# A change to a kernel

A Trainium2 kernel in raw Bass for eight cores. Each change is traced through the code before it is run; then its result is given, and at the end why.

## The inputs

From the reference program:

~~~python
D_MODEL = 2048
BATCH = 1
SEQ = 512
DEPTH = 1
N_HEADS_A = 8
HEAD_DIM_A = 128
D_A = N_HEADS_A * HEAD_DIM_A
MOBA_BLOCK = 256
MOBA_TOPK = 3
Q_CHUNK = 32
N_BUCKETS = 32
MAX_DISTANCE = 128
N_HEADS_B = 8
QK_DIM_B = 128
V_DIM_B = 128
D_B_QK = N_HEADS_B * QK_DIM_B
D_B = N_HEADS_B * V_DIM_B
RET_CHUNK = 128
ROT_BASE = 10000.0
D_PLE = 256
EPS = 1e-6
SPLIT_SIZES = (D_A, D_A, D_A, D_A, D_B_QK, D_B_QK, D_B, D_B, D_MODEL, D_MODEL)
D_IN = sum(SPLIT_SIZES)
kernel_name = 'hybrid_moba_retention_gated_block'
_drawn_inputs = setup_inputs
def setup_inputs(seed: int = 0) -> dict:
    key = jax.random.key(seed)
    ks = jax.random.split(key, 13)
    f32 = jnp.float32
    nrm = lambda k, shape, s: jax.random.normal(k, shape, f32) * s
    return {
        'x': nrm(ks[0], (BATCH, SEQ, D_MODEL), 1.0),
        'p': nrm(ks[1], (DEPTH, BATCH, SEQ, D_PLE), 1.0),
        'g_mix': 1.0 + nrm(ks[2], (DEPTH, D_MODEL), 0.02),
        'w_in': nrm(ks[3], (DEPTH, D_MODEL, D_IN), D_MODEL ** -0.5),
        'w_a': nrm(ks[4], (DEPTH, D_A, D_MODEL), D_A ** -0.5),
        'w_b': nrm(ks[5], (DEPTH, D_B, D_MODEL), D_B ** -0.5),
        'w_out': nrm(ks[6], (DEPTH, D_MODEL, D_MODEL), D_MODEL ** -0.5),
        'g_ple': 1.0 + nrm(ks[7], (DEPTH, D_MODEL), 0.02),
        'w_ple_gate': nrm(ks[8], (DEPTH, D_MODEL, D_MODEL), D_MODEL ** -0.5),
        'w_ple_proj': nrm(ks[9], (DEPTH, D_PLE, D_MODEL), D_PLE ** -0.5),
        'rel_bias': nrm(ks[10], (N_BUCKETS, N_HEADS_A), 0.5),
        'g_final': 1.0 + nrm(ks[11], (D_MODEL,), 0.02),
    }
def setup_inputs(seed=0):
    import zlib
    import numpy as np
    out = dict(_drawn_inputs(seed))
    spreads = {}
    factors = {'g_mix': 4.705, 'g_ple': 8.0, 'rel_bias': 3.112, 'g_final': 2.905}
    for name, (base, spread) in spreads.items():
        noise = np.random.default_rng([zlib.crc32(name.encode()), seed]).standard_normal(out[name].shape)
        drawn = base * np.exp(spread * noise) if base else spread * noise
        out[name] = __import__('jax').numpy.asarray(drawn.astype(out[name].dtype))
    for name, factor in factors.items():
        out[name] = (out[name] * factor).astype(out[name].dtype)
    return out
~~~

## The kernel

This version passes the check below. Parts that the changes do not touch are left out, as marked.

~~~python
from contextlib import ExitStack
import numpy as np
import concourse.bass as bass
from concourse import mybir
CORES = 8
P = 128
S, D = 512, 2048
NH, DH = 8, 128
D_A = NH * DH
D_PLE = 256
EPS = 1e-6
BUCKETS, MAX_DISTANCE = 32, 128
BLOCK = 256
ROT_BASE = 10000.0
MASK = -1.0e30
BIG = 1.0e38
KT = D // P
TT = S // P
OWN = S // CORES
PER = OWN // TT
CH = 512
STEP = 2 * CH
PAIRS = NH // 2
CHUNKS = KT // 2
REV = S + PER
WIDTH = [(TT - kt) * P for kt in range(TT)]
SEEN = [sum(WIDTH[:kt]) for kt in range(TT + 1)]
F32, F32R = mybir.dt.float32, mybir.dt.float32r
ACT = mybir.ActivationFunctionType
ALU = mybir.AluOpType
AX = mybir.AxisListType
COPY = ACT.Copy
SCALE = float(DH) ** -0.5
UNITS = [("q_b", "h", KT), ("q_a", "h", KT), ("z_b", "h", KT), ("z_a", "h", KT), ("g_b0", "h", KT), ("g_b1", "h", KT),
# ... lines 35 to 37 left out
UNIT = {name: i for i, (name, *_) in enumerate(UNITS)}
ACC = {"q_b": 4, "q_a": 5, "z_b": 4, "z_a": 5, "g_b0": 4, "g_b1": 4, "g_a0": 4, "g_a1": 4, "ple0": 4, "ple1": 4, "b0": 4,
       "b1": 5, "a0": 0, "a1": 2, "out0": 4, "out1": 5, "gate0": 0, "gate1": 3}
TURN_BANK, SCORE_BANK, FOLD_BANK, MEAN_BANK = 6, 7, 5, 2
Y_BANK = 7, 1
RING = 9
HIS = 3
CTX_RING = 4
BEHIND = 2
X_SLOTS, EXTRA_SLOTS = 16, 4
LONG = {"own_turn": 1.5, "own": 0.87, "keys": 5.6, "fold": 1.2, "scores_a": 3.85, "ctx": 2.0, "val": 0.9,
        "unit_turn": 0.65, "scores_b": 1.0, "turn_b": 0.6, "turn_a": 0.55, "x_rms": 2.0, "y_turn": 0.6}
DRAWN_OUT, DRAWN_OUT_END = 1.06, 180.0
BLOCK_LONG = 1.53
BLOCKS = "own", "keys", "fold", "val", "xT", "xn"
LEAD = 4.0
SPLIT_AHEAD = 4
BLOCK_AHEAD = 3
SOFT = (0.0, 3.0, 0.8, 2.4), (3.0, 3.0, 0.8, 2.4), (5.6, 2.4, 0.8, 2.0), (7.6, 2.0, 0.8, 2.0)
KEPT = 6
class Plan:
    def __init__(self):
        self.entries, self.due = [], []
        self.pe, self.dma, self.s = 9.0, 3.0, 0
        self.own = []
        self.hold, self.keep = False, 0
    def emit(self, kind, *rest):
        if kind in BLOCKS:
            self.entries.append((kind, self.s) + rest)
            self.s += 1
            self.dma += BLOCK_LONG
        else:
            self.entries.append((kind,) + rest)
        self.pe += LONG.get(kind, 0.0) * (DRAWN_OUT if self.pe < DRAWN_OUT_END else 1.0)
    def flush(self, everything=False):
        while self.due and (everything or self.due[0][0] <= self.pe):
            _, (entry, *later) = self.due.pop(0)
            self.emit(*entry)
            if later:
                self.chain(*later)
    def chain(self, first, *later):
        delay, *entry = first
        self.due.append((self.pe + delay, (entry,) + later))
        self.due.sort(key=lambda d: d[0])
    def job(self, delay, *entry):
        self.chain((delay,) + entry)
    def step(self, kind, *rest, behind=()):
        self.emit(kind, *rest)
        for entry in behind:
            self.emit(*entry)
        self.hold = False
        self.flush()
    def split(self, *block):
        at, passed = len(self.entries), 0
        while at and self.entries[at - 1][0] not in ("keys", "x_square", "split") and passed < SPLIT_AHEAD:
            at -= 1
            passed += self.entries[at][0] in BLOCKS
        self.entries.insert(at, ("split",) + block)
    def want(self, *names):
        for name in names:
            self.own += [(UNIT[name], k) for k in range(UNITS[UNIT[name]][2])]
    def own_step(self):
        u, k = self.own.pop(0)
        self.emit("own", u, k)
        name, _, steps = UNITS[u]
        if k == steps - 1:
            self.hold = True
            self.emit("unit_out", u)
            if name[:2] == "q_" or name[0] == "a" or name[:3] == "out":
                self.chain((1.4, "unit_turn", u), (0.0, "unit_in", u))
            if name[:4] == "gate":
                self.job(1.0, "unit_in", u)
        self.flush()
    def fill(self, most=99, least=0):
        n = 0
        while len(self.own) > self.keep and n < most and (n < least or (not self.hold and self.dma + BLOCK_LONG <= self.pe - LEAD)):
            self.own_step()
            n += 1
def make_plan():
    plan = Plan()
    step, job, fill = plan.step, plan.job, plan.fill
    plan.emit("load", "gains")
    plan.want("q_b", "q_a", "z_b", "z_a", "g_b0", "g_b1", "g_a0", "g_a1", "ple0", "ple1")
    for k in range(CHUNKS):
        plan.split("xT", k)
        plan.split("keys", 0, k)
        plan.emit("xT", k)
        step("keys", 0, k, behind=[("x_square", k)])
        if k == 0:
            for name in ("eyes", "x_tok"):
                plan.emit("load", name)
            plan.dma += 1.6
            job(0.0, "own_scale")
            plan.emit("own_turn")
            job(0.0, "own_rms")
        if k == 3:
            plan.emit("load", "bias")
            plan.emit("load", "turn")
            plan.dma += 2.0
            job(0.0, "bias_row")
        if k == 5:
            plan.emit("load", "gap")
            plan.dma += 0.8
            plan.chain(*[(4.0, "decay_made", pair) for pair in range(PAIRS)])
        if k:
            fill()
# ... lines 144 to 164 left out
    def context(n):
        step("ctx", n)
        plan.emit("ctx_out", n)
    def fold(ft):
        step("fold", ft)
        plan.emit("fold_in", ft)
    values = []
    def value():
        if values:
            step("val", values.pop(0))
    def scores(c):
        plan.emit("xn", c)
        step("scores_a", c)
        plan.emit("split", "xn", c)
# ... lines 179 to 181 left out
        fold(2 * c + 1)
        fill(least=1)
        if c:
            scores(c - 1)
    fill(least=2)
    scores(CHUNKS - 1)
    for b in range(TT):
        soft, exp, norm, turn = SOFT[b]
        plan.chain((soft, "soft", b), (exp, "exp", b), (norm, "norm", b), (turn, "turn_a", b), (0.0, "p_a", b))
    for j in range(CHUNKS + BEHIND):
        while values:
            fill(most=2)
            value()
# ... lines 195 to 198 left out
            plan.want("b0", "b1")
            plan.keep = KEPT
        if j < CHUNKS:
            values += [2 * j, 2 * j + 1]
        if j >= BEHIND:
            if j == BEHIND:
                assert ("p_a", TT - 1) in plan.entries
            values += [KT + 2 * (j - BEHIND), KT + 2 * (j - BEHIND) + 1]
        for n in values:
            context(n)
    fill()
    while values:
        value()
# ... lines 212 to 214 left out
    plan.flush(everything=True)
# ... lines 216 to 220 left out
        plan.own = [(u, k) for half in range(2) for u in pair for k in range(half * KT // 2, (half + 1) * KT // 2)]
# ... lines 222 to 226 left out
    plan.flush(everything=True)
    plan.emit("finish")
    return plan.entries
def queue_order(plan):
    order = []
    for e in plan:
        if e[0] in BLOCKS or e[0] == "load":
            at, passed = len(order), 0
            while e[0] in ("xT", "keys") and at and order[at - 1][0] == "own" and passed < BLOCK_AHEAD:
                at, passed = at - 1, passed + 1
            order.insert(at, e)
    return order
PLAN = make_plan()
QUEUE = queue_order(PLAN)
STREAM = [e for e in PLAN if e[0] in BLOCKS]
WEIGHTS = [e for e in STREAM if e[0] not in ("xT", "xn")]
W_OF = {(e[0],) + e[2:]: w for w, e in enumerate(WEIGHTS)}
S_OF = {(e[0],) + e[2:]: e[1] for e in STREAM}
CTX_OF = {e[1]: i for i, e in enumerate(e for e in PLAN if e[0] == "ctx")}
SPLIT_OF = {e[1:]: n for n, e in enumerate(e for e in PLAN if e[0] == "split")}
RING_SLOT = X_SLOTS
HI_SLOT = RING_SLOT + RING
EXTRA_SLOT = HI_SLOT + HIS
SLOTS = EXTRA_SLOT + EXTRA_SLOTS
def share_slots():
    lands, highs = {}, {}
    free = [(RING_SLOT + i, None) for i in range(RING)]
    high = [(HI_SLOT + i, None) for i in range(HIS)]
    queue = [e[1] for e in QUEUE if e[0] in BLOCKS]
    def give():
        while free and queue:
            lands[queue.pop(0)] = free.pop(0)
    splits_left = 2 * CHUNKS
    for e in PLAN:
        give()
        if e[0] == "split" and S_OF[e[1:]] not in lands:
            raise ValueError(f"{e} comes before a slot for its block")
        if e[0] == "split" and e[1] == "keys":
            highs[S_OF[e[1:]]] = high.pop(0)
            splits_left -= 1
        if e[0] in ("own", "fold", "val", "keys"):
            former = "step", W_OF[(e[0],) + e[2:]]
            free.append((lands[e[1]][0], former))
            if e[0] == "keys":
                (high if len(high) < splits_left else free).append((highs[e[1]][0], former))
        elif e[0] == "split" and e[1] in ("xT", "xn"):
            free.append((lands[S_OF[e[1:]]][0], (e[1], e[2])))
        elif e[0] == "scores_a" and e[1] == CHUNKS - 1:
            free += [(EXTRA_SLOT + i, ("scores_a", e[1])) for i in range(EXTRA_SLOTS)]
        elif e[0] == "ctx" and e[1] >= KT and e[1] % 2:
            i = (e[1] - KT) // 2
            free += [(i, ("ctx", e[1])), (CHUNKS + i, ("ctx", e[1]))]
    give()
    return lands, highs
LANDS, HIGHS = share_slots()
LANDINGS = {s: 1 + sum(LANDS[t][0] == LANDS[s][0] for t in before) for before, s in
            ((order[:i], s) for order in [[e[1] for e in QUEUE if e[0] in BLOCKS]] for i, s in enumerate(order))}
def own_positions(core):
    i, tile = np.arange(OWN) // TT, np.arange(OWN) % TT
    return P * (TT - 1 - tile) + PER * core + PER - 1 - i
def shape_constants(core):
# ... lines 288 to 303 left out
    gap = np.tile(np.where(diff >= 0, diff, BIG).astype(f), (2, 1))
    log_gamma = np.repeat(np.log(gamma).astype(f).reshape(PAIRS, 2).T, OWN, axis=0)
    eye, own = np.eye(P, dtype=f), np.eye(OWN, dtype=f)
    turn = np.stack([cos, sin], axis=1)
    eyes = np.concatenate([eye, np.tile(own, (2, 2)), log_gamma], axis=1)
# ... lines 309 to 311 left out
def hybrid_block(nc, w_stream, x_t, x_n, x_tok, p_own, gains, g_final, rel_bias, c_onehot, c_mask, c_turn, c_turn_own,
                 c_gap, c_eyes, c_halves, out):
    bias_row = nc.dram_tensor("bias_row", [NH, REV], F32)
    top = [(nc.sbuf_base + 31) // 32 * 32]
    def place(name, shape, dt=F32):
        offset = top[0]
        top[0] += (4 * int(np.prod(shape[1:])) + 31) // 32 * 32
        assert top[0] <= nc.sbuf_usable_end, (name, top[0], nc.sbuf_usable_end)
        return nc.alloc_sbuf_tensor_at(name, shape, dt, offset=offset), offset
    def overlay(base, size):
        used = [0]
        def put(name, shape, dt=F32):
            offset = base + used[0]
            used[0] += 4 * int(np.prod(shape[1:]))
            assert used[0] <= size, (name, used[0], size)
            return nc.alloc_sbuf_tensor_at(name, shape, dt, offset=offset)
        return put
    KIB = 1024
    xT_hi, x_at = place("xT_hi", [P, KT, S], F32R)
    xT_lo, _ = place("xT_lo", [P, KT, S], F32R)
    over_x = overlay(x_at, 64 * KIB)
    xn_hi, xn_lo = over_x("xn_hi", [P, KT, TT, P], F32R), over_x("xn_lo", [P, KT, TT, P], F32R)
    place("ring", [P, RING + HIS, STEP])
    qk_hi, qk_at = place("qk_hi", [P, 2, 2, CH], F32R)
    qk_lo, _ = place("qk_lo", [P, 2, 2, CH], F32R)
    x_sq = overlay(qk_at, 16 * KIB)("x_sq", [P, 3, STEP])
    over_slots, over_raw = overlay(x_at, 4 * STEP * SLOTS), overlay(x_at, 4 * STEP * SLOTS)
    slots = [over_slots(f"slot{i}", [P, STEP], F32R) for i in range(SLOTS)]
    raw = [over_raw(f"raw{i}", [P, STEP]) for i in range(SLOTS)]
    k_rot, k_at = place("k_rot", [P, 4, S])
    k_swap, _ = place("k_swap", [P, 4, S])
    turn_sb, _ = place("turn_sb", [P, 2, S])
    cos_sb, sin_sb = turn_sb[:, 0, :], turn_sb[:, 1, :]
    over_k = overlay(k_at, 20 * KIB)
    pA_hi, pA_lo = over_k("pA_hi", [P, SEEN[TT]], F32R), over_k("pA_lo", [P, SEEN[TT]], F32R)
    pB_hi, pB_at = place("pB_hi", [P, SEEN[TT]], F32R)
    pB_lo, _ = place("pB_lo", [P, SEEN[TT]], F32R)
    over_bias = overlay(pB_at, 10 * KIB)
    onehot, mask_row = over_bias("onehot", [BUCKETS, REV]), over_bias("mask_row", [NH, REV])
    bias_vec, rel_sb = over_bias("bias_vec", [NH, REV]), over_bias("rel_sb", [BUCKETS, NH])
    decay, decay_at = place("decay", [P, PAIRS, S])
    probs_a = overlay(decay_at, 8 * KIB)("probs_a", [P, SEEN[TT]])
    table, _ = place("table", [P, S])
    ctx_sb, _ = place("ctx_sb", [P, CTX_RING, CH])
    h, _ = place("h", [P, KT, OWN])
    x_row, _ = place("x_row", [P, 2, CH])
    t_ga, _ = place("t_ga", [P, 2, CH])
    t_gb, _ = place("t_gb", [P, 2, CH])
    ple, _ = place("ple", [P, 2, CH])
    z_a, _ = place("z_a", [P, CH])
    z_b, _ = place("z_b", [P, CH])
    q_a, _ = place("q_a", [P, NH, OWN])
    q_b, _ = place("q_b", [P, NH, OWN])
    y_a, y_a_at = place("y_a", [P, NH, OWN])
    q_swap = overlay(y_a_at, 2 * KIB)("q_swap", [P, NH, OWN])
    y_b, _ = place("y_b", [P, NH, OWN])
    nat, _ = place("nat", [P, 2, CH])
    probs, probs_at = place("probs", [P, S])
    y_row = overlay(probs_at, 2 * KIB)("y_row", [P, CH])
    gap = overlay(probs_at, 2 * KIB)("gap", [P, S])
    inv_x, _ = place("inv_x", [P, S])
    over_tail = overlay(k_at, 20 * KIB)
    m_f, x1_f = over_tail("m_f", [P, KT, OWN]), over_tail("x1_f", [P, KT, OWN])
    x1, x2 = over_tail("x1", [P, 2, CH]), over_tail("x2", [P, 2, CH])
    x2_g = over_tail("x2_g", [P, 2, CH])
    over_tail_b = overlay(pB_at, 10 * KIB)
    result, gate_t = over_tail_b("result", [P, 2, CH]), over_tail_b("gate_t", [P, 2, CH])
    over_decay = overlay(decay_at, 8 * KIB)
    junk, g_sb = over_decay("junk", [P, 2, CH]), over_decay("g_sb", [2, 2, CH])
    x_junk = overlay(decay_at, 8 * KIB)("x_junk", [P, 2, CH])
    p_sb, _ = place("p_sb", [P, 2, OWN])
    eyes, _ = place("eyes", [P, 2 * P + PAIRS])
    ident, join, log_gamma = eyes[:, 0:P], eyes[:, P:2 * P], eyes[:, 2 * P:]
    halves_sb, _ = place("halves_sb", [2, P])
    ones, _ = place("ones", [P, P])
    g_cols, _ = place("g_cols", [P, 2, KT])
    gmix_col, gple_col = g_cols[:, 0, :], g_cols[:, 1, :]
    turn_own, _ = place("turn_own", [P, 2, OWN])
    cos_own, sin_own = turn_own[:, 0, :], turn_own[:, 1, :]
    eps_col, _ = place("eps_col", [P, 1])
    own_ss, _ = place("own_ss", [P, 1])
    inv_own, _ = place("inv_own", [P, 1])
    inv_half, _ = place("inv_half", [P, 1])
    inv_quarter, _ = place("inv_quarter", [P, 1])
    inv_scale, _ = place("inv_scale", [P, 1])
    gate_sum, _ = place("gate_sum", [P, 1])
    finite, _ = place("finite", [P, 1])
    cap, _ = place("cap", [P, 1])
    neg_max, _ = place("neg_max", [P, TT])
    row_sum, _ = place("row_sum", [P, TT])
    row_inv, _ = place("row_inv", [P, TT])
    y_ss, _ = place("y_ss", [P, PAIRS])
    y_inv, _ = place("y_inv", [P, PAIRS])
    x1_ss, _ = place("x1_ss", [P, 2])
    x2_ss, _ = place("x2_ss", [P, 2])
    inv1, _ = place("inv1", [P, 1])
    inv1_half, _ = place("inv1_half", [P, 1])
    inv2, _ = place("inv2", [P, 1])
    root_warm, _ = place("root_warm", [P, 1])
    with ExitStack() as ctx:
        bank = [ctx.enter_context(nc.psum_tensor(f"bank{i}", [P, CH], F32)) for i in range(8)]
# ... lines 413 to 416 left out
        def sem(name):
            return ctx.enter_context(nc.semaphore(name))
# ... lines 419 to 425 left out
        xT_first, hi_ready, lo_ready, step_done = sem("xT_first"), sem("hi_ready"), sem("lo_ready"), sem("step_done")
# ... lines 427 to 432 left out
        nat_ready, unit_turned = sem("nat_ready"), sem("unit_turned")
# ... lines 434 to 436 left out
        k_swapped, k_cos, k_sin, k_rotated = sem("k_swapped"), sem("k_cos"), sem("k_sin"), sem("k_rotated")
        scores_b_done, probs_b_ready, p_b_turned = sem("scores_b_done"), sem("probs_b_ready"), sem("p_b_turned")
# ... lines 439 to 452 left out
        gate_tanh, gate_added, x2_ready, x2_squared, x2_scaled = (sem("gate_tanh"), sem("gate_added"), sem("x2_ready"),
                                                                  sem("x2_squared"), sem("x2_scaled"))
        x2_summed, x2_root, inv2_ready, result_ready = sem("x2_summed"), sem("x2_root"), sem("inv2_ready"), sem("result_ready")
        out_stored = sem("out_stored")
        block = ctx.enter_context(nc.Block())
        def blocks(tile):
            return tile.rearrange("p (b t) -> p b t", t=OWN)
        def tiles(row):
            return row.rearrange("p (j c) -> p j c", c=P)
        def per_token(row):
            return row.unsqueeze(1).broadcast_to([P, NH, OWN])
        def raw_of(s):
            return raw[LANDS[s][0]][:, :]
        def landing(s):
            return raw_landed[LANDS[s][0]], 16 * LANDINGS[s]
        def raw_wait(eng, s):
            semaphore, value = landing(s)
            eng.wait_ge(semaphore, value)
        def acc_of(unit):
            return bank[ACC[UNITS[unit][0]]]
# ... lines 473 to 476 left out
        def unit_done(eng, unit):
            eng.wait_ge(step_done, W_OF["own", unit, UNITS[unit][2] - 1] + 1)
        def context_bank(n):
            return bank[((3, FOLD_BANK), (0, 2))[n // KT][n % 2]]
        turn_units = [e[1] for e in PLAN if e[0] == "unit_turn"]
        def parts_of(kind, *rest):
            if kind == "xT":
                k = rest[0]
                return [t[:, 2 * k:2 * k + 2, :].rearrange("p k n -> p (k n)") for t in (xT_hi, xT_lo)]
            if kind == "xn":
                k = rest[0]
                return [t[:, 2 * k:2 * k + 2, :, :].rearrange("p k t n -> p (k t n)") for t in (xn_hi, xn_lo)]
            s = S_OF[(kind,) + rest]
            return slots[HIGHS[s][0]][:, :], slots[LANDS[s][0]][:, :]
        def pB_part(weights, kt, pair):
            n = TT - kt
            part = weights[:, SEEN[kt]:SEEN[kt] + n * P].rearrange("p (b h t) -> p h b t", b=n, h=NH)
            return part[:, 2 * pair:2 * pair + 2, :, :]
        def turned_pair(kt):
            n = TT - kt
            part = score_bank[:, kt * P:(kt + 1) * P].rearrange("p (h t b) -> p h b t", h=2, b=TT)
            return part[:, :, 0:n, :]
        def folded(ft):
            return fold_banks[ft % 2][:, :].rearrange("p (n b) -> p b n", b=TT)
        def pA_part(weights, kt, b):
            return weights[:, SEEN[kt] + b * P:SEEN[kt] + (b + 1) * P]
        @block.sync
        def _(sp):
            def slot_empty(former):
                if former is None:
                    return
                kind, i = former
                if kind == "step":
                    sp.wait_ge(step_done, i + 1)
                elif kind == "scores_a":
                    sp.wait_ge(scores_a_done, i + 1)
                elif kind == "ctx":
                    sp.wait_ge(ctx_done, CTX_OF[i] + 1)
                else:
                    sp.wait_ge(lo_ready, SPLIT_OF[kind, i] + 1)
                    if kind == "xT":
                        sp.wait_ge(x_squared, i + 1)
            for e in QUEUE:
                kind = e[0]
                if kind in BLOCKS:
                    s = e[1]
                    slot_empty(LANDS[s][1])
                    if kind == "xT":
                        src = x_t[e[2]]
                    elif kind == "xn":
                        src = x_n[e[2]]
                    else:
                        src = w_stream[W_OF[(kind,) + e[2:]]]
                    semaphore, _ = landing(s)
                    sp.dma_start(raw_of(s), src).then_inc(semaphore, 16)
                elif kind == "load":
                    what = e[1]
                    if what == "gains":
                        sp.dma_start(g_cols[:, :, :], gains).then_inc(gains_landed, 16)
                    elif what == "eyes":
                        sp.dma_start(eyes[:, :], c_eyes).then_inc(eyes_landed, 16)
                        sp.dma_start(halves_sb[:, :], c_halves).then_inc(eyes_landed, 16)
                    elif what == "x_tok":
                        sp.dma_start(x_row[:, :, :], x_tok).then_inc(row_landed, 16)
                    elif what == "bias":
                        sp.dma_start(rel_sb[:, :], rel_bias).then_inc(bias_in_landed, 16)
                        sp.dma_start(onehot[:, :], c_onehot).then_inc(bias_in_landed, 16)
                        sp.dma_start(mask_row[:, :], c_mask).then_inc(bias_in_landed, 16)
                        sp.dma_start(p_sb[:, :, :], p_own).then_inc(p_landed, 16)
                    elif what == "turn":
                        sp.dma_start(turn_sb[:, :, :], c_turn).then_inc(turn_landed, 16)
                        sp.dma_start(turn_own[:, :, :], c_turn_own).then_inc(turn_landed, 16)
                    elif what == "gap":
                        sp.dma_start(gap[:, :], c_gap).then_inc(gap_landed, 16)
                    elif what == "bias_table":
                        sp.wait_ge(bias_stored, 16)
                        for head in range(NH):
                            sp.dma_start(table[head * PER:(head + 1) * PER, :],
                                         bass.AP(bias_row, head * REV, [[1, PER], [1, S]])).then_inc(table_landed, 16)
                    elif what == "g_rows":
                        sp.wait_ge(p_a_turned, TT)
                        sp.dma_start(g_sb[:, :, :].rearrange("p u c -> p (u c)"), g_final).then_inc(rows_landed, 16)
            for u in range(2):
                sp.wait_ge(result_ready, u + 1)
                sp.dma_start(out[:, u, :], result[:, u, :]).then_inc(out_stored, 16)
            sp.wait_ge(out_stored, 32)
        @block.gpsimd
        def _(pool):
            pool.wait_ge(inv_x_ready, 1)
            for pair in range(PAIRS):
                pool.wait_ge(decay_made, pair + 1)
                for i in range(2):
                    if i:
                        pool.wait_ge(decay_scaled, 2 * pair + 1)
                    pool.tensor_tensor(decay[:, pair, :], decay[:, pair, :], inv_x[:, :], ALU.mult
                                       ).then_inc(decay_scaled, 1)
        @block.tensor
        def _(pe):
            def passes(acc, st_hi, st_lo, mv_hi, mv_lo, first, last):
                pe.matmul(acc, st_hi, mv_hi, start=first, stop=False)
                pe.matmul(acc, st_hi, mv_lo, start=False, stop=False)
                return pe.matmul(acc, st_lo, mv_hi, start=False, stop=last)
            def split_ready(*what):
                pe.wait_ge(hi_ready, SPLIT_OF[what] + 1)
                pe.wait_ge(lo_ready, SPLIT_OF[what] + 1)
            def halves(acc, st, left, right, first, last):
                pe.matmul(acc[0:OWN, :], st, left, start=first, stop=last)
                return pe.matmul(acc[OWN:P, :], st, right, start=first, stop=last)
            def key_bank_empty(n):
                pe.wait_ge(k_cos, n + 1)
                pe.wait_ge(k_swapped, 2 * (n + 1))
            def own_step(s, u, k):
                name, operand, steps = UNITS[u]
                if k == 0:
                    former = [other for other, *_ in UNITS[:u] if ACC[other] == ACC[name]]
                    if former:
                        pe.wait_ge(*emptied[former[-1]])
                    elif name == "q_a":
                        pe.wait_ge(bias_added, 2)
                    if name in ("b1", "a0", "a1", "gate1"):
                        pe.wait_ge(ctx_ready, 2 * KT)
                    if operand == "h":
                        pe.wait_ge(h_ready, 2)
                    elif operand == "p":
                        pe.wait_ge(p_landed, 16)
                    elif operand in ("y_a", "y_b"):
                        pe.wait_ge(y_ready, 1 if operand == "y_b" else 2)
                if operand == "m" and k in (0, KT // 2):
                    pe.wait_ge(m_ready, 1 if k == 0 else 2)
                if operand == "x1" and k in (0, KT // 2):
                    pe.wait_ge(x1_f_ready, 1 if k == 0 else 2)
                raw_wait(pe, s)
                st = {"h": h, "p": p_sb, "y_a": y_a, "y_b": y_b, "m": m_f, "x1": x1_f}[operand]
                halves(acc_of(u), st[:, k, :], raw_of(s)[:, 0:CH], raw_of(s)[:, CH:], k == 0, k == steps - 1
                       ).then_inc(step_done, 1)
# ... lines 612 to 640 left out
            def scores_a_step(c):
                pe.wait_ge(qk_lo_ready, 2 * (c + 1))
                if c == 0:
                    key_bank_empty(7)
                for f in range(2):
                    ft = 2 * c + f
                    hi, lo = tiles(qk_hi[:, c % 2, f, :]), tiles(qk_lo[:, c % 2, f, :])
                    for b in range(TT):
                        w = WIDTH[b]
                        mm = passes(moba[b], hi[:, b, :], lo[:, b, :], xT_hi[:, ft, 0:w], xT_lo[:, ft, 0:w],
                                    ft == 0 and b < 3, ft == KT - 1 and b != 1)
                mm.then_inc(scores_a_done, 1)
            def ctx_bank(n):
                return context_bank(n)
# ... lines 655 to 690 left out
            def turn_row(row, to=turn_bank):
                for j in range(4):
                    mm = pe.transpose(to[:, j * P:(j + 1) * P], row[:, j * P:(j + 1) * P], ident)
                return mm
# ... lines 695 to 819 left out
        def _(act):
            act.wait_ge(consts_set, 2)
            act.activation(root_warm[:, :], eps_col[:, :], ACT.Square)
            for e in PLAN:
# ... lines 824 to 869 left out
                elif kind == "unit_out":
# ... lines 871 to 873 left out
                    if name in ("q_b", "q_a"):
                        unit_done(act, u)
                        act.wait_ge(inv_cols_ready, 3)
                        act.activation(nat[:, u, :], acc, COPY, scale=inv_scale[:, 0:1]).then_inc(nat_ready, 1)
                    elif name in ("z_a", "z_b"):
                        unit_done(act, u)
# ... lines 880 to 882 left out
                    elif name[:2] == "g_":
                        unit_done(act, u)
                        tanh = t_ga if name[2] == "a" else t_gb
                        act.activation(tanh[:, int(name[3]), :], acc, ACT.Tanh, scale=inv_half[:, 0:1]).then_inc(g_ready, 1)
                    elif name[:3] == "ple":
                        unit_done(act, u)
                        act.activation(ple[:, int(name[3]), :], acc, COPY, scale=0.5).then_inc(ple_ready, 1)
                    elif name[:3] == "out":
                        i = int(name[3])
                        act.wait_ge(x1_ready, i + 1)
                        act.wait_ge(y_squared, 1)
                        act.activation(junk[:, i, :], x1[:, i, :], ACT.Square, accum_out=x1_ss[:, i:i + 1]).then_inc(x1_squared, 1)
                    elif name[:4] == "gate":
                        i = int(name[4])
                        unit_done(act, u)
                        act.wait_ge(inv1_half_ready, 1)
                        act.activation(gate_t[:, i, :], acc, ACT.Tanh, scale=inv1_half[:, 0:1]).then_inc(gate_tanh, 1)
                        if i:
                            act.activation(root_warm[:, :], eps_col[:, :], ACT.Sqrt)
                elif kind == "unit_in":
                    u = e[1]
                    name = UNITS[u][0]
                    if name in ("q_b", "q_a"):
                        act.wait_ge(unit_turned, turn_units.index(u) + 1)
                        if name == "q_a":
                            act.activation(q_a[:, :, :], blocks(turn_bank[:, :]), COPY).then_inc(q_a_ready, 1)
                        else:
                            act.wait_ge(q_cos, 1)
# ... lines 911 to 913 left out
                    elif name in ("a0", "a1"):
                        i = int(name[1])
                        act.wait_ge(unit_turned, turn_units.index(u) + 1)
                        act.activation(m_f[:, i * NH:(i + 1) * NH, :], blocks(turn_bank[:, :]), COPY).then_inc(m_ready, 1)
                    elif name[:4] == "gate":
                        i = int(name[4])
                        act.wait_ge(x2_ready, i + 1)
                        act.wait_ge(x1_squared, 2)
                        act.activation(junk[:, i, :], x2[:, i, :], ACT.Square, accum_out=x2_ss[:, i:i + 1]).then_inc(x2_squared, 1)
                elif kind == "k_turn":
                    half, j = e[1:]
                    n = 4 * half + j
                    if half:
                        act.wait_ge(k_rotated, j + 1)
                    act.wait_ge(k_cos, n + 1)
                    for to, at in ((0, 64), (64, 0)):
# ... lines 930 to 991 left out
        def _(dve):
            dve.memset(eps_col[:, :], EPS).then_inc(consts_set, 1)
            dve.memset(ones[:, :], 1.0).then_inc(consts_set, 1)
            for e in PLAN:
# ... lines 996 to 1049 left out
                elif kind == "unit_out":
# ... lines 1051 to 1064 left out
                    elif name in ("a0", "a1"):
# ... lines 1066 to 1071 left out
                        dve.wait_ge(b_gated, i + 1)
                        dve.tensor_tensor(t_ga[:, i, :], t_ga[:, i, :], t_gb[:, i, :], ALU.add).then_inc(merged_ready, 1)
                    elif name[:3] == "out":
                        i = int(name[3])
                        unit_done(dve, u)
                        dve.tensor_tensor(x1[:, i, :], x_row[:, i, :], acc, ALU.add).then_inc(x1_ready, 1)
                elif kind == "unit_in":
                    u = e[1]
                    name = UNITS[u][0]
                    if name == "q_b":
                        dve.wait_ge(unit_turned, turn_units.index(u) + 1)
                        dve.wait_ge(turn_landed, 32)
                        dve.tensor_tensor(q_b[:, :, :], blocks(turn_bank[:, :]), per_token(cos_own), ALU.mult
                                          ).then_inc(q_cos, 1)
                        dve.wait_ge(q_swapped, 2)
                        dve.tensor_tensor(q_swap[:, :, :], q_swap[:, :, :], per_token(sin_own), ALU.mult).then_inc(q_sin, 1)
                        dve.wait_ge(q_cos, 1)
                        dve.wait_ge(q_sin, 1)
                        dve.tensor_tensor(q_b[:, :, :], q_b[:, :, :], q_swap[:, :, :], ALU.add).then_inc(q_rotated, 1)
                    elif name[:3] == "out":
                        i = int(name[3])
                        dve.wait_ge(unit_turned, turn_units.index(u) + 1)
                        dve.tensor_tensor(x1_f[:, i * NH:(i + 1) * NH, :], blocks(turn_bank[:, :]),
                                          gple_col[:, i * NH:(i + 1) * NH].unsqueeze(2).broadcast_to([P, NH, OWN]), ALU.mult
                                          ).then_inc(x1_f_ready, 1)
                    elif name[:4] == "gate":
                        i = int(name[4])
                        dve.wait_ge(gate_tanh, i + 1)
                        dve.wait_ge(ple_ready, 2)
                        dve.scalar_tensor_tensor(out=gate_t[:, i, :], in0=gate_t[:, i, :], scalar=1.0, in1=ple[:, i, :],
                                                 op0=ALU.add, op1=ALU.mult).then_inc(gate_added, 1)
                        dve.wait_ge(gate_added, i + 1)
                        dve.tensor_tensor(x2[:, i, :], x1[:, i, :], gate_t[:, i, :], ALU.add).then_inc(x2_ready, 1)
                        dve.wait_ge(x2_ready, i + 1)
                        dve.wait_ge(rows_spread, i + 1)
                        dve.tensor_tensor(x2_g[:, i, :], x2[:, i, :], bank[ACC["out0"] + i][:, :], ALU.mult).then_inc(x2_scaled, 1)
                elif kind == "k_turn":
                    half, j = e[1:]
                    dve.wait_ge(step_done, W_OF["keys", half, CHUNKS - 1] + 1)
                    dve.wait_ge(turn_landed, 32)
                    if half:
                        dve.wait_ge(scores_b_done, 1 + j // 2)
                    dve.tensor_tensor(k_rot[:, j, :], key_banks[j][:, :], cos_sb, ALU.mult).then_inc(k_cos, 1)
                elif kind == "k_sum":
                    half, j = e[1:]
                    n = 4 * half + j
                    dve.wait_ge(k_swapped, 2 * (n + 1))
                    dve.tensor_tensor(k_swap[:, j, :], k_swap[:, j, :], sin_sb, ALU.mult).then_inc(k_sin, 1)
                    dve.wait_ge(k_cos, n + 1)
                    dve.wait_ge(k_sin, n + 1)
                    dve.tensor_tensor(k_rot[:, j, :], k_rot[:, j, :], k_swap[:, j, :], ALU.add).then_inc(k_rotated, 1)
                elif kind == "decay":
                    pair = e[1]
                    dve.wait_ge(scores_b_done, pair + 1)
                    dve.wait_ge(decay_scaled, 2 * pair + 2)
                    if pair:
                        dve.wait_ge(p_b_turned, pair)
                    dve.tensor_tensor(probs[:, :], score_bank[:, :], decay[:, pair, :], ALU.mult).then_inc(probs_b_ready, 1)
                elif kind == "p_b":
                    pair = e[1]
# ... lines 1132 to 1182 left out
                elif kind == "y_out":
                    br = e[1]
                    dve.wait_ge(step_done, W_OF["val", br * KT + KT - 1] + 1)
                    dve.wait_ge(z_ready, 2)
                    dve.wait_ge(y_turned if br else y_squared, 1)
                    dve.scalar_tensor_tensor(out=y_row[:, :], in0=bank[Y_BANK[br]][:, :], scalar=inv_quarter[:, 0:1],
                                             in1=(z_a if br else z_b)[:, :], op0=ALU.mult, op1=ALU.mult).then_inc(y_gated, 1)
                    if br == 0:
                        dve.wait_ge(y_root, 1)
# ... lines 1192 to 1194 left out
                        dve.tensor_tensor(tiles(y_row[:, :]), tiles(y_row[:, :]),
                                          y_inv[:, :].unsqueeze(2).broadcast_to([P, PAIRS, P]), ALU.mult).then_inc(y_normed, 1)
                elif kind == "x1_rms":
                    dve.wait_ge(x1_root, 1)
                    dve.reciprocal(inv1[:, :], inv1[:, :]).then_inc(inv1_ready, 1)
                    dve.wait_ge(inv1_ready, 1)
                    dve.tensor_scalar(inv1_half[:, :], inv1[:, :], 0.5, None, ALU.mult).then_inc(inv1_half_ready, 1)
                elif kind == "finish":
                    dve.wait_ge(x2_root, 1)
                    dve.reciprocal(inv2[:, :], inv2[:, :]).then_inc(inv2_ready, 1)
                    dve.wait_ge(inv2_ready, 1)
                    dve.wait_ge(x2_scaled, 2)
                    for i in range(2):
                        dve.tensor_scalar(result[:, i, :], x2_g[:, i, :], inv2[:, 0:1], None, ALU.mult
                                          ).then_inc(result_ready, 1)
def own_columns(w):
    return w.reshape(P, 4, 2, P).transpose(0, 2, 1, 3).reshape(P, STEP)
def stream_blocks(w_in, w_a, w_b, w_out, w_pg, w_pp):
    at = {name: i * D_A for i, name in enumerate(["q_a", "k_a", "v_a", "z_a", "q_b", "k_b", "v_b", "z_b"])}
    at["g_a"], at["g_b"] = 8 * D_A, 8 * D_A + D
# ... lines 1215 to 1242 left out
def to_rows(x):
    return np.ascontiguousarray(x.reshape(OWN, 2, 4, 2, P).transpose(3, 0, 1, 2, 4).reshape(P, 2, CH))
def unpack(rows):
    return rows.reshape(2, OWN, 2, 4, P).transpose(1, 2, 3, 0, 4).reshape(OWN, D)
def kernel(**inputs):
# ... lines 1248 to 1271 left out
    args = {name: nc.dram_tensor(f"in_{name}", a.shape, F32, kind="ExternalInput").ap() for name, a in maps[0].items()}
    out = nc.dram_tensor("out", [P, 2, CH], F32, kind="ExternalOutput").ap()
    hybrid_block(nc, out=out, **args)
    arrays = [{f"in_{name}": a for name, a in m.items()} for m in maps]
    result = run_bass_kernel_spmd(nc, arrays, core_ids=list(range(CORES)))
# ... lines 1277 to 1281 left out
~~~

## The check

Each version is built for the chip and then run in the instruction-level simulator with its race detector on. The run must end, and the outputs must be finite and agree with the reference within bounds. A version can fail by a data race, a semaphore race, a deadlock, NaN or inf, wrong values, a read of memory that it has not written, or a refusal by the build. The simulator fills memory that was never written with NaN and refuses most reads of bytes that still belong to an earlier tile.

## Change 1, to the kernel above

~~~diff
--- before.py
+++ after.py
@@ -47,14 +47,15 @@
 X_SLOTS, EXTRA_SLOTS = 16, 4
 LONG = {"own_turn": 1.5, "own": 0.87, "keys": 5.6, "fold": 1.2, "scores_a": 3.85, "ctx": 2.0, "val": 0.9,
         "unit_turn": 0.65, "scores_b": 1.0, "turn_b": 0.6, "turn_a": 0.55, "x_rms": 2.0, "y_turn": 0.6}
-DRAWN_OUT, DRAWN_OUT_END = 1.06, 180.0
-BLOCK_LONG = 1.53
+DRAWN_OUT, DRAWN_OUT_END = 1.16, 190.0
+BLOCK_LONG = 1.57
 BLOCKS = "own", "keys", "fold", "val", "xT", "xn"
 LEAD = 4.0
 SPLIT_AHEAD = 4
 BLOCK_AHEAD = 3
 SOFT = (0.0, 3.0, 0.8, 2.4), (3.0, 3.0, 0.8, 2.4), (5.6, 2.4, 0.8, 2.0), (7.6, 2.0, 0.8, 2.0)
 KEPT = 6
+RESERVE = 14
 class Plan:
     def __init__(self):
         self.entries, self.due = [], []
@@ -116,6 +117,7 @@
 def make_plan():
     plan = Plan()
     step, job, fill = plan.step, plan.job, plan.fill
+    plan.keep = RESERVE
     plan.emit("load", "gains")
     plan.want("q_b", "q_a", "z_b", "z_a", "g_b0", "g_b1", "g_a0", "g_a1", "ple0", "ple1")
     for k in range(CHUNKS):
@@ -130,11 +132,14 @@
             job(0.0, "own_scale")
             plan.emit("own_turn")
             job(0.0, "own_rms")
+        if k == 1:
+            plan.emit("load", "bias")
+            plan.dma += 0.4
+        if k == 2:
+            job(0.0, "bias_row")
         if k == 3:
-            plan.emit("load", "bias")
             plan.emit("load", "turn")
-            plan.dma += 2.0
-            job(0.0, "bias_row")
+            plan.dma += 1.6
         if k == 5:
             plan.emit("load", "gap")
             plan.dma += 0.8
@@ -185,6 +190,7 @@
             scores(c - 1)
     fill(least=2)
     scores(CHUNKS - 1)
+    plan.keep = 0
     for b in range(TT):
         soft, exp, norm, turn = SOFT[b]
         plan.chain((soft, "soft", b), (exp, "exp", b), (norm, "norm", b), (turn, "turn_a", b), (0.0, "p_a", b))
@@ -202,6 +208,8 @@
             values += [2 * j, 2 * j + 1]
         if j >= BEHIND:
             if j == BEHIND:
+                while ("p_a", TT - 1) not in plan.entries:
+                    plan.own_step()
                 assert ("p_a", TT - 1) in plan.entries
             values += [KT + 2 * (j - BEHIND), KT + 2 * (j - BEHIND) + 1]
         for n in values:
@@ -244,10 +252,14 @@
 S_OF = {(e[0],) + e[2:]: e[1] for e in STREAM}
 CTX_OF = {e[1]: i for i, e in enumerate(e for e in PLAN if e[0] == "ctx")}
 SPLIT_OF = {e[1:]: n for n, e in enumerate(e for e in PLAN if e[0] == "split")}
+LAST_H = [e[2:] for e in STREAM if e[0] == "own" and UNITS[e[2]][1] == "h"][-1]
 RING_SLOT = X_SLOTS
 HI_SLOT = RING_SLOT + RING
 EXTRA_SLOT = HI_SLOT + HIS
-SLOTS = EXTRA_SLOT + EXTRA_SLOTS
+NAT_SLOT = EXTRA_SLOT + EXTRA_SLOTS
+TURN_SLOT = NAT_SLOT + 1
+QUERY_SLOT = TURN_SLOT + 2
+OWN_SLOT = QUERY_SLOT + 1
 def share_slots():
     lands, highs = {}, {}
     free = [(RING_SLOT + i, None) for i in range(RING)]
@@ -267,11 +279,18 @@
         if e[0] in ("own", "fold", "val", "keys"):
             former = "step", W_OF[(e[0],) + e[2:]]
             free.append((lands[e[1]][0], former))
+            if e[0] == "own" and e[2:] == LAST_H:
+                free.append((OWN_SLOT, former))
             if e[0] == "keys":
                 (high if len(high) < splits_left else free).append((highs[e[1]][0], former))
         elif e[0] == "split" and e[1] in ("xT", "xn"):
             free.append((lands[S_OF[e[1:]]][0], (e[1], e[2])))
+        elif e == ("unit_turn", UNIT["q_a"]):
+            free.append((NAT_SLOT, ("unit_turn", 2)))
+        elif e == ("k_sum", 1, 3):
+            free += [(TURN_SLOT + i, ("k_sum", NH)) for i in range(2)]
         elif e[0] == "scores_a" and e[1] == CHUNKS - 1:
+            free.append((QUERY_SLOT, ("queries", 0)))
             free += [(EXTRA_SLOT + i, ("scores_a", e[1])) for i in range(EXTRA_SLOTS)]
         elif e[0] == "ctx" and e[1] >= KT and e[1] % 2:
             i = (e[1] - KT) // 2
@@ -335,9 +354,13 @@
     qk_hi, qk_at = place("qk_hi", [P, 2, 2, CH], F32R)
     qk_lo, _ = place("qk_lo", [P, 2, 2, CH], F32R)
     x_sq = overlay(qk_at, 16 * KIB)("x_sq", [P, 3, STEP])
-    over_slots, over_raw = overlay(x_at, 4 * STEP * SLOTS), overlay(x_at, 4 * STEP * SLOTS)
-    slots = [over_slots(f"slot{i}", [P, STEP], F32R) for i in range(SLOTS)]
-    raw = [over_raw(f"raw{i}", [P, STEP]) for i in range(SLOTS)]
+    slots, raw = [], []
+    def landing_slots(base, size, count):
+        over_slots, over_raw = overlay(base, size), overlay(base, size)
+        for _ in range(count):
+            slots.append(over_slots(f"slot{len(slots)}", [P, STEP], F32R))
+            raw.append(over_raw(f"raw{len(raw)}", [P, STEP]))
+    landing_slots(x_at, 4 * STEP * NAT_SLOT, NAT_SLOT)
     k_rot, k_at = place("k_rot", [P, 4, S])
     k_swap, _ = place("k_swap", [P, 4, S])
     turn_sb, _ = place("turn_sb", [P, 2, S])
@@ -353,29 +376,30 @@
     probs_a = overlay(decay_at, 8 * KIB)("probs_a", [P, SEEN[TT]])
     table, _ = place("table", [P, S])
     ctx_sb, _ = place("ctx_sb", [P, CTX_RING, CH])
-    h, _ = place("h", [P, KT, OWN])
+    h, h_at = place("h", [P, KT, OWN])
     x_row, _ = place("x_row", [P, 2, CH])
     t_ga, _ = place("t_ga", [P, 2, CH])
     t_gb, _ = place("t_gb", [P, 2, CH])
     ple, _ = place("ple", [P, 2, CH])
     z_a, _ = place("z_a", [P, CH])
     z_b, _ = place("z_b", [P, CH])
-    q_a, _ = place("q_a", [P, NH, OWN])
+    q_a, q_at = place("q_a", [P, NH, OWN])
     q_b, _ = place("q_b", [P, NH, OWN])
     y_a, y_a_at = place("y_a", [P, NH, OWN])
     q_swap = overlay(y_a_at, 2 * KIB)("q_swap", [P, NH, OWN])
     y_b, _ = place("y_b", [P, NH, OWN])
-    nat, _ = place("nat", [P, 2, CH])
+    nat, nat_at = place("nat", [P, 2, CH])
+    landing_slots(nat_at, 4 * KIB, 1)
+    landing_slots(k_at + 10 * KIB, 8 * KIB, 2)
+    landing_slots(q_at, 4 * KIB, 1)
+    landing_slots(h_at, 4 * KIB, 1)
     probs, probs_at = place("probs", [P, S])
     y_row = overlay(probs_at, 2 * KIB)("y_row", [P, CH])
     gap = overlay(probs_at, 2 * KIB)("gap", [P, S])
     inv_x, _ = place("inv_x", [P, S])
-    over_tail = overlay(k_at, 20 * KIB)
+    over_tail = overlay(k_at, 8 * KIB)
     m_f, x1_f = over_tail("m_f", [P, KT, OWN]), over_tail("x1_f", [P, KT, OWN])
-    x1, x2 = over_tail("x1", [P, 2, CH]), over_tail("x2", [P, 2, CH])
-    x2_g = over_tail("x2_g", [P, 2, CH])
-    over_tail_b = overlay(pB_at, 10 * KIB)
-    result, gate_t = over_tail_b("result", [P, 2, CH]), over_tail_b("gate_t", [P, 2, CH])
+    x1, x2, x2_g = x_row, t_gb, ple
     over_decay = overlay(decay_at, 8 * KIB)
     junk, g_sb = over_decay("junk", [P, 2, CH]), over_decay("g_sb", [2, 2, CH])
     x_junk = overlay(decay_at, 8 * KIB)("x_junk", [P, 2, CH])
@@ -512,6 +536,13 @@
                     sp.wait_ge(scores_a_done, i + 1)
                 elif kind == "ctx":
                     sp.wait_ge(ctx_done, CTX_OF[i] + 1)
+                elif kind == "unit_turn":
+                    sp.wait_ge(unit_turned, i)
+                elif kind == "k_sum":
+                    sp.wait_ge(k_rotated, i)
+                elif kind == "queries":
+                    sp.wait_ge(scores_b_done, PAIRS)
+                    sp.wait_ge(step_done, W_OF["fold", KT - 1] + 1)
                 else:
                     sp.wait_ge(lo_ready, SPLIT_OF[kind, i] + 1)
                     if kind == "xT":
@@ -558,7 +589,7 @@
                         sp.dma_start(g_sb[:, :, :].rearrange("p u c -> p (u c)"), g_final).then_inc(rows_landed, 16)
             for u in range(2):
                 sp.wait_ge(result_ready, u + 1)
-                sp.dma_start(out[:, u, :], result[:, u, :]).then_inc(out_stored, 16)
+                sp.dma_start(out[:, u, :], x2_g[:, u, :]).then_inc(out_stored, 16)
             sp.wait_ge(out_stored, 32)
         @block.gpsimd
         def _(pool):
@@ -896,7 +927,7 @@
                         i = int(name[4])
                         unit_done(act, u)
                         act.wait_ge(inv1_half_ready, 1)
-                        act.activation(gate_t[:, i, :], acc, ACT.Tanh, scale=inv1_half[:, 0:1]).then_inc(gate_tanh, 1)
+                        act.activation(x2[:, i, :], acc, ACT.Tanh, scale=inv1_half[:, 0:1]).then_inc(gate_tanh, 1)
                         if i:
                             act.activation(root_warm[:, :], eps_col[:, :], ACT.Sqrt)
                 elif kind == "unit_in":
@@ -1098,10 +1129,10 @@
                         i = int(name[4])
                         dve.wait_ge(gate_tanh, i + 1)
                         dve.wait_ge(ple_ready, 2)
-                        dve.scalar_tensor_tensor(out=gate_t[:, i, :], in0=gate_t[:, i, :], scalar=1.0, in1=ple[:, i, :],
+                        dve.scalar_tensor_tensor(out=x2[:, i, :], in0=x2[:, i, :], scalar=1.0, in1=ple[:, i, :],
                                                  op0=ALU.add, op1=ALU.mult).then_inc(gate_added, 1)
                         dve.wait_ge(gate_added, i + 1)
-                        dve.tensor_tensor(x2[:, i, :], x1[:, i, :], gate_t[:, i, :], ALU.add).then_inc(x2_ready, 1)
+                        dve.tensor_tensor(x2[:, i, :], x1[:, i, :], x2[:, i, :], ALU.add).then_inc(x2_ready, 1)
                         dve.wait_ge(x2_ready, i + 1)
                         dve.wait_ge(rows_spread, i + 1)
                         dve.tensor_tensor(x2_g[:, i, :], x2[:, i, :], bank[ACC["out0"] + i][:, :], ALU.mult).then_inc(x2_scaled, 1)
@@ -1205,7 +1236,7 @@
                     dve.wait_ge(inv2_ready, 1)
                     dve.wait_ge(x2_scaled, 2)
                     for i in range(2):
-                        dve.tensor_scalar(result[:, i, :], x2_g[:, i, :], inv2[:, 0:1], None, ALU.mult
+                        dve.tensor_scalar(x2_g[:, i, :], x2_g[:, i, :], inv2[:, 0:1], None, ALU.mult
                                           ).then_inc(result_ready, 1)
 def own_columns(w):
     return w.reshape(P, 4, 2, P).transpose(0, 2, 1, 3).reshape(P, STEP)
~~~

### Trace

1. The hunks in diff order.
 - Constants: `DRAWN_OUT` 1.16, end 190, `BLOCK_LONG` 1.57, new `RESERVE = 14`.
 - `make_plan`: keep 14 at first; bias load at k=1, `bias_row` at k=2, keep 0 after the last `scores`, and a `while` ahead of the `p_a` assert.
 - `LAST_H` and slot numbers: NAT 32, TURN 33-34, QUERY 35, OWN 36; the name `SLOTS` goes.
 - `share_slots`: four new sources of free slots.
 - Allocation: `landing_slots` over `nat`, `k_swap`/`turn_sb`, `q_a`/`q_b` and `h`; `x1, x2, x2_g = x_row, t_gb, ple`; `result` and `gate_t` go.
 - `slot_empty`: three new wait kinds.
 - Tail: ACT writes gate tanh to `x2`, DVE works in place, the output DMA reads `x2_g`.

2. Slot numbering. Base slots: 16 + 9 + 3 + 4 = 32, so `NAT_SLOT` is 32. The first call spans 32 x 4 KiB = 128 KiB, equal to xT 64 + ring 48 + qk 16. Later calls append nat (32), two at `k_at + 10 KIB` (33, 34), `q_at` (35), `h_at` (36). Indices and order agree. Sizes: nat 2*512*4 = 4 KiB, q_a + q_b = 2 + 2 KiB placed consecutively, h 16*64*4 = 4 KiB. All fit.

3. Does anything still use `SLOTS`? No printed line does after the change. The creation of `raw_landed` lies in left-out lines, so its length cannot be read; nothing is concluded from it.

4. NAT slot. `nat[:, u, :]` is written by ACT for units 0 and 1 and turned by PE. It is freed at `("unit_turn", UNIT["q_a"])` with `sp.wait_ge(unit_turned, 2)`. `want` lists q_b before q_a, so q_b is the first turn and q_a the second. Value 2 arrives on the second turn's completion, and the Trainium skill's tensor engine page has matmuls ending in program order. ACT's writes precede through `nat_ready`. No other printed line writes `nat`.

5. TURN slots cover `k_at` + 10 to 18 KiB: `k_swap` from its 2 KiB mark, and the cos half of `turn_sb` (16 to 18). pA_hi and pA_lo are 1280*4 = 5 KiB each, ending at 10 KiB, so they are disjoint. Readers of cos are the `k_turn` multiplies; readers of `k_swap` are the `k_sum` pair. `k_rotated` rises once per `k_sum`, after waits on `k_cos` n+1 and `k_sin` n+1. The eighth rise needs all eight sums, and sin at 18 to 20 is untouched. The DMA waits for 8 = `NH`.

6. QUERY slot. `q_b` serves scores_b and `q_a` serves folds. The wait is `scores_b_done >= 4` and `step_done >= W_OF["fold", 15] + 1`; `fold(2*c+1)` with c=7 gives 15, so the key exists. DVE's rotation of q_b ends before scores_b can use it. Could this wait block the queue for ever? Only if a scores_b stood after the last scores_a and needed later blocks. The emission of scores_b is in the left-out part of `make_plan`, so no fault can be claimed there.

7. OWN slot. `LAST_H` is the last h-operand step in stream order, g_a1 k=15. Its `step_done` value covers every earlier PE read of `h`, and `p`, `y`, `m`, `x1` steps read other buffers. That one semaphore is enough.

8. Queue deadlock. `give()` runs at every plan entry, and a consumed block without a slot fails at `lands[e[1]]`. Thus each slot's release precedes, in plan order, every need for the block that follows. PE, ACT and DVE walk the same `PLAN`, so the added formers respect one order.

9. Bias moved earlier. q_a's first step waits `bias_added` 2, so `bias_row` must precede it in the plan. Run by hand: after keys k=1, pe = 9 + 6.5 + 1.74 + 6.5 = 23.7 and dma = 3 + 4*1.57 + 1.6 + 0.4 = 11.3. The test `dma + 1.57 <= pe - 4` passes for about 13 own steps, all q_b. At k=2 the job is due at once; the first own step's `flush` emits it, and q_b ends at step 16 with `hold` set. q_a therefore starts only after keys k=3. At the old place, after k=3's keys, the first fill step would have been q_a itself, so the move is needed. The bias matmul's bank lies in left-out lines.

10. Held steps. Own total is 8*16 + 2*2 = 132; the last 14 are ten of g_a1 and four of ple, all on bank 4, which is outside the context banks 3, 5, 0, 2 and Y banks 7, 1. z_a on bank 5 ends at own step 64. The pace is about 6 per keys step in half 0 and 8 in half 1, so z_a is over before the folds use bank 5.

11. Can the new `while` pop an empty list? The last soft chain needs about 7.6 + 2.0 + 0.8 + 2.0 = 12.4, a little more for granularity. Before the assert there are ctx 0-3 (8.0) and val 0-3 (3.6), and up to 14 own steps of 0.87 (12.2). That is about 24, and `flush` in each step emits due entries. It ends before exhaustion provided the reserve is intact.

12. `x1` on `x_row`: `x1 = x_row + acc` is elementwise in place, one half per i. Squares and the gate sum read it later, as residual; the early x_tok uses precede by far.

13. `x2` on `t_gb`: ACT's tanh overwrites half i. The last printed reader is DVE's `t_ga + t_gb`. Chain: `merged_ready`, turn of a, `m_ready`, out steps, `x1_f_ready` 2, last gate step, `unit_done`. Ordered, the turn's own wait being left out. In DVE, the second in-place operation waits `gate_added` i+1, covering same-engine read after write.

14. `x2_g` on `ple`: half i is read by the scalar_tensor_tensor, then written after `gate_added` and `x2_ready`. Gate 1 reads the other half. The final multiply waits `x2_scaled` 2, and the output DMA waits `result_ready` u+1 on the half it reads. ACT's write of ple precedes by `ple_ready` 2.

15. `over_tail` of 8 KiB holds m_f 4 + x1_f 4, ending below the slots at 10 KiB. Removed `result`/`gate_t` have no remaining printed use.

16. No printed line yields a fault. The riskiest access is the DMA into `k_swap` and cos, closed by `sp.wait_ge(k_rotated, i)` with i = 8. Residual risks are left-out uses of `SLOTS`, `nat` or the bias bank. The forecast is a pass.

Verdict before the run: it passes the check (chance of passing: 77 in 100).

### Result

The version passed the check. It also gave the right result on a Trainium2 chip.

## Why change 1 passed

A near version deadlocked:

~~~text
DeadlockException: Deadlock detected!
simulate(): machine quiescent with 7 timeline(s) still parked — deadlock:
  Core 0: PE waits for DVE, DVE waits for PE.
  Core 0: PE is stuck at I-1044 (EventSemaphore, just before kernel.py:611): bias_added (Sem166) is 0 and must be >= 2. DVE I-3929 (TensorTensor, kernel.py:1073) would add 1, but DVE is stuck at it; 1 more instruction would add to it.
  Core 0: DVE is stuck at I-3929 (TensorTensor, kernel.py:1073): bias_mm (Sem165) is 0 and must be >= 1. PE I-1049 (Matmult, kernel.py:753) would add 1, but comes 4 instructions after I-1044, where PE is stuck; 1 more instruction would add to it.
[cut]
~~~

From that version to this one:

~~~diff
--- before.py
+++ after.py
@@ -133,9 +133,12 @@
             plan.emit("own_turn")
             job(0.0, "own_rms")
+        if k == 1:
+            plan.emit("load", "bias")
+            plan.dma += 0.4
+        if k == 2:
+            job(0.0, "bias_row")
         if k == 3:
-            plan.emit("load", "bias")
             plan.emit("load", "turn")
-            plan.dma += 2.0
-            job(0.0, "bias_row")
+            plan.dma += 1.6
         if k == 5:
             plan.emit("load", "gap")
~~~

The place most easily broken is the order of the bias matmul against the first `q_a` step on PE. `own_step` makes that step wait: `elif name == "q_a": pe.wait_ge(bias_added, 2)`. DVE adds to `bias_added` only after `bias_mm`, which a PE matmul raises. PE runs its plan entries in order, so `bias_row` must stand before the first `q_a` own step.

The change secures this with `if k == 2: job(0.0, "bias_row")` and the earlier `plan.emit("load", "bias")`. At k=2 the job is due at once, and the first own step's `flush` emits it. Steps of `q_b` may still follow; `q_a` cannot have started, because by step 9's count only about 13 of the 16 `q_b` steps stand before k=2, and the last of them sets `hold`.

In the near version the job stood at k=3. The deadlock message shows the result: PE is stuck at I-1044 on `bias_added` 0, needing 2; DVE at I-3929 waits for `bias_mm`; and the PE matmul that would raise it, I-1049, comes 4 instructions after I-1044. A semaphore wait ahead of its own cause on one engine's in-order stream can never be met. The rule comes from the code and the message. The differing lines are exactly this move, with its load and its `plan.dma` amounts.

That the new tail aliases and slots hold on other timings was not run.

The trace in hindsight. The forecast was right. Step 9 decided it: it named the wait on `bias_added` and found that at the old place "the first fill step would have been q_a itself, so the move is needed", which the near version's message bears out. In step 10, `want` lists `ple0` and `ple1` last, two steps each by the trace's own total of 132, so the last 14 are ten of `g_a1` and four of ple, and `ACC` puts all three units on bank 4. Steps 3, 6, 9, 10 and 13 leaned on left-out lines; the pass settles the doubts about `SLOTS` and the bias bank for this build.

To carry over. When a plan's fill pace or reserve changes, check that each entry raising a semaphore still precedes, on the same in-order engine, the wait whose chain depends on it.
